# A change to a kernel

A Trainium2 kernel in raw Bass. Each change is traced through the code before it is run; then its result is given, and at the end why.

## The inputs

From the reference program:

~~~python
D_MODEL = 1024
BATCH = 1
SEQ = 128
DEPTH = 1
DEC_BATCH = 1
DEC_SEQ = 512
PAST_LEN = 256
GRID_W = 64
GLA_HEADS = 4
GLA_DK = 64
GLA_DV = 128
GLA_QK = GLA_HEADS * GLA_DK
GLA_V = GLA_HEADS * GLA_DV
GLA_LOWRANK = 16
GLA_GATE_NORM = 16.0
GLA_CHUNK = 64
NA_HEADS = 8
NA_HD = 64
NA_W = NA_HEADS * NA_HD
NA_WIN_ROWS = 8
NA_WIN_COLS = 16
D_FF = 2816
CONV_W = 3
EPS = 1e-6
Q_BLOCK = 128
IN_SIZES = (GLA_QK, GLA_QK, GLA_V, GLA_V, GLA_LOWRANK, GLA_LOWRANK, NA_W, NA_W, NA_W, D_MODEL, D_MODEL)
D_IN = sum(IN_SIZES)
kernel_name = 'hybrid_gla_natten_prefix_dit_step'
_drawn_inputs = setup_inputs
def setup_inputs(seed: int = 0) -> dict:
    key = jax.random.key(seed)
    ks = jax.random.split(key, 28)
    nrm = lambda kk, shape, s=1.0: jax.random.normal(kk, shape, jnp.float32) * s
    gain = lambda kk, shape: 1.0 + 0.02 * jax.random.normal(kk, shape, jnp.float32)
    L = DEPTH
    return {
        'x_prompt': nrm(ks[0], (BATCH, SEQ, D_MODEL)),
        'x_sample': nrm(ks[1], (DEC_BATCH, DEC_SEQ, D_MODEL)),
        'c': nrm(ks[2], (DEC_BATCH, D_MODEL)),
        'cache_na_k': nrm(ks[3], (DEC_BATCH, L, PAST_LEN, NA_HEADS, NA_HD)),
        'cache_na_v': nrm(ks[4], (DEC_BATCH, L, PAST_LEN, NA_HEADS, NA_HD)),
        'state_gla_fwd': nrm(ks[5], (DEC_BATCH, L, GLA_HEADS, GLA_DK, GLA_DV), 2.0),
        'state_gla_bwd': nrm(ks[6], (DEC_BATCH, L, GLA_HEADS, GLA_DK, GLA_DV), 2.0),
        'c_ctx': nrm(ks[7], (D_MODEL,)),
        'w_ada': nrm(ks[8], (L, D_MODEL, 6 * D_MODEL), 0.3 * D_MODEL ** -0.5),
        'b_ada': nrm(ks[9], (L, 6 * D_MODEL), 0.02),
        'g_norm_mix': gain(ks[10], (L, D_MODEL)),
        'w_in': nrm(ks[11], (L, D_MODEL, D_IN), D_MODEL ** -0.5),
        'w_alpha_fwd': nrm(ks[12], (L, GLA_LOWRANK, GLA_QK), GLA_LOWRANK ** -0.5),
        'b_alpha_fwd': nrm(ks[13], (L, GLA_QK), 0.1),
        'w_alpha_bwd': nrm(ks[14], (L, GLA_LOWRANK, GLA_QK), GLA_LOWRANK ** -0.5),
        'b_alpha_bwd': nrm(ks[15], (L, GLA_QK), 0.1),
        'g_gla_norm': gain(ks[16], (L, GLA_DV)),
        'g_q_norm': gain(ks[17], (L, NA_HD)),
        'g_k_norm': gain(ks[18], (L, NA_HD)),
        'rpb': nrm(ks[19], (L, NA_HEADS, 2 * NA_WIN_ROWS - 1, 2 * NA_WIN_COLS - 1), 0.1),
        'w_gla_o': nrm(ks[20], (L, GLA_V, D_MODEL), GLA_V ** -0.5),
        'w_na_o': nrm(ks[21], (L, NA_W, D_MODEL), NA_W ** -0.5),
        'w_out': nrm(ks[22], (L, D_MODEL, D_MODEL), D_MODEL ** -0.5),
        'g_norm_ffn': gain(ks[23], (L, D_MODEL)),
        'w_up': nrm(ks[24], (L, D_MODEL, 2 * D_FF), D_MODEL ** -0.5),
        'w_conv': nrm(ks[25], (L, CONV_W, 2 * D_FF), CONV_W ** -0.5),
        'b_conv': nrm(ks[26], (L, 2 * D_FF), 0.02),
        'w_down': nrm(ks[27], (L, D_FF, D_MODEL), D_FF ** -0.5),
    }
def setup_inputs(seed=0):
    import zlib
    import numpy as np
    out = dict(_drawn_inputs(seed))
    spreads = {}
    factors = {'cache_na_k': 8.0,
     'cache_na_v': 7.984,
     'state_gla_fwd': 8.0,
     'state_gla_bwd': 8.0,
     'g_gla_norm': 37.787,
     'g_q_norm': 8.0,
     'g_k_norm': 8.049,
     'rpb': 8.0,
     'w_na_o': 2.776,
     'g_norm_ffn': 8.0,
     'b_conv': 8.0}
    for name, (base, spread) in spreads.items():
        noise = np.random.default_rng([zlib.crc32(name.encode()), seed]).standard_normal(out[name].shape)
        drawn = base * np.exp(spread * noise) if base else spread * noise
        out[name] = __import__('jax').numpy.asarray(drawn.astype(out[name].dtype))
    for name, factor in factors.items():
        out[name] = (out[name] * factor).astype(out[name].dtype)
    return out
~~~

## The kernel

This version passes the check below. Parts that the changes do not touch are left out, as marked.

~~~python
from contextlib import ExitStack
import concourse.bass as bass
from concourse import mybir
P = 128
F32 = mybir.dt.float32
F32R = mybir.dt.float32r
U8 = mybir.dt.uint8
I32 = mybir.dt.int32
ACT = mybir.ActivationFunctionType
ALU = mybir.AluOpType
AX = mybir.AxisListType
D = 1024
NK = D // P
# ... lines 14 to 34 left out
C_POST = C_MG + 8
C_OUT = C_POST + 16
C_UP = C_OUT + 8
N_PLAIN = 2
C_WIN = C_UP + 2 * N_PLAIN
H_DOWN = C_WIN + 7 * (NF - N_PLAIN)
L_DOWN = C_WIN + 6 * (NF - N_PLAIN)
# ... lines 42 to 63 left out
OUT_BANK = {(0, 0): ("PJ", 0), (1, 0): ("PJ", 1), (2, 0): ("PA", 2), (0, 1): ("PA", 3), (1, 1): ("PJ", 2), (2, 1): ("PJ", 3),
            (3, 0): ("PA", 0), (3, 1): ("PA", 1), (4, 0): ("PJ", 1), (4, 1): ("PJ", 3)}
DOWN_BANK = {(0, 0): ("PA", 0), (1, 0): ("PA", 1), (2, 0): ("PA", 2), (3, 0): ("PA", 3), (4, 0): ("PJ", 0),
             (0, 1): ("PJ", 1), (1, 1): ("PJ", 2), (2, 1): ("PJ", 3), (3, 1): ("PA", 0), (4, 1): ("PA", 1)}
OUT_ORDER = [(0, 0), (1, 0), (2, 0), (0, 1), (1, 1), (2, 1), (3, 0), (4, 0), (3, 1), (4, 1)]
DOWN_ORDER = [(t, c) for c in range(2) for t in range(5)]
KEYS = [(0, 256), (64, 0), (192, 0), (256, 512)]
# ... lines 71 to 76 stand in the diff
                    g_mix, w_in, w_af, b_af, w_ab, b_ab, g_gla, g_q, g_k, rpb, w_gla_o, w_na_o, w_out,
                    g_ffn, w_up, w_conv, b_conv, w_down, tables, level_masks,
                    y_prompt, y_sample, new_k, new_v, new_sf, new_sb):
    with ExitStack() as ctx:
        base = 16512
        def at(name, offset, shape, dt=F32):
            return nc.alloc_sbuf_tensor_at(name, [P] + list(shape), dt, offset=base + offset)
        def sem(name):
            return ctx.enter_context(nc.semaphore(name))
# ... lines 86 to 95 left out
        RAW = 3712
        wraw = at("wraw", RAW, [2, 8, P])
        whi = at("whi", RAW + 8192, [2, 8, P], F32R)
        wlo = at("wlo", RAW + 16384, [2, 8, P], F32R)
        H = RAW + 24576
        h_hi = at("h_hi", H, [NK, TOK], F32R)
        h_lo = at("h_lo", H + 20480, [NK, TOK], F32R)
        R = H + 40960
        x_rows = at("x_rows", R + 25600, [NT, D])
        ada = [at(f"ada{g}", o, [NK, 4 * P]) for g, o in enumerate((H, R + 0, R + 46080, R + 62464))]
        mod_rows = at("mod_rows", R + 91232, [4, P])
        x_sq2 = at("x_sq2", R + 93280, [D])
        xT = at("xT", R + 107616, [NK, TOK])
        x_sq = at("x_sq", R + 87136, [D])
# ... lines 110 to 163 left out
        mix_hi = at("mix_hi", R + 0, [NK, TOK], F32R)
        mix_lo = at("mix_lo", R + 20480, [NK, TOK], F32R)
        ada_rest = at("ada_rest", R + 40960, [4, 2, 4 * P])
        rows_all = at("rows_all", R + 135296, [8, P])
        cond_rest = at("cond_rest", R + 65024, [NK, 32])
        rest_rows = at("rest_rows", R + 66048, [P])
        sn = at("sn", R + 57344, [TOK])
# ... lines 171 to 176 stand in the diff
        h2_t = at("h2_t", R + 114688, [2, TOK])
        x2_ss = at("x2_ss", R + 122624, [NT])
        x2_rs = at("x2_rs", R + 122656, [NT])
        x2 = at("x2", R + 123008, [NT, D])
        U_LEN = 648
        u_all = at("u_all", R + 0, [3, U_LEN])
        ua, ug = u_all[:, 0:2, :], u_all[:, 2, :]
# ... lines 184 to 207 left out
        act_late = at("act_late", H + 12288, [7, TOK], F32R)
        def raw_part(j, name):
            half, k0 = {"A11": (1, 0), "A12": (1, 4), "A21": (0, 0), "A22": (0, 4)}[name]
            return (wraw if j % 2 else raw_even)[:, half, k0:k0 + 4, :]
# ... lines 212 to 223 left out
        g2_rows = at("g2_rows", H, [2, D])
        down_diag = at("down_diag", H + 8192, [2, 4, P])
# ... lines 226 to 234 left out
        def first_rows(w):
            return w[:, 0, :, 0:32].unsqueeze(2).to_broadcast([P, 8, 4, 32])
# ... lines 237 to 252 left out
        def by_half(t):
            return t.rearrange("p (b n) -> p b n", b=2)
        tab_in = sem("tab_in")
        ones_in = sem("ones_in")
        x_in = [sem(f"x_in{i}") for i in range(3)]
        cvec_in, vec_in = sem("cvec_in"), sem("vec_in")
        past_in, mask_in = sem("past_in"), sem("mask_in")
        rpb_in = sem("rpb_in")
# ... lines 261 to 266 stand in the diff
        vec_ps, vec_done = sem("vec_ps"), sem("vec_done")
        cond_sg, cond_done, cvec_done = sem("cond_sg"), sem("cond_done"), sem("cvec_done")
        xt_ps, xt_cp_act, xt_cp_dve, x_sqd, x_sq2d, xn_set = (sem(n) for n in (
            "xt_ps", "xt_cp_act", "xt_cp_dve", "x_sqd", "x_sq2d", "xn_set"))
        kct_ps, kct_cp = sem("kct_ps"), sem("kct_cp")
        rows_set, mod_ps, mod_set, a1_set = sem("rows_set"), sem("mod_ps"), sem("mod_set"), sem("a1_set")
        rs_ln, rs_done = sem("rs_ln"), sem("rs_done")
        ht_set, hhi_set, hlo_set = sem("ht_set"), sem("hhi_set"), sem("hlo_set")
        bias8_set = sem("bias8_set")
        tile_ready, tile_freed = sem("tile_ready"), sem("tile_freed")
# ... lines 277 to 287 left out
            "og_sqd", "og_st", "og_ln", "og_rsd", "og_n", "og_g", "og_hid", "og_lod"))
        nvt_ps, nvt_cp, nv_stored = sem("nvt_ps"), sem("nvt_cp"), sem("nv_stored")
        bias_set, sqq_set, sqk_set, sq_ps, sq_ln, sq_rs, nqk_set, ko_ps, ko_cp, ko_stored = (sem(n) for n in (
            "bias_set", "sqq_set", "sqk_set", "sq_ps", "sq_ln", "sq_rs", "nqk_set", "ko_ps", "ko_cp", "ko_stored"))
        sc_ps, sc_mx, sc_cp, sc_exp, pt_ps, pt_cp, pv_ps, rin_set, weight_set, pv_cp, gate_cp = (sem(n) for n in (
            "sc_ps", "sc_mx", "sc_cp", "sc_exp", "pt_ps", "pt_cp", "pv_ps", "rin_set", "weight_set", "pv_cp", "gate_cp"))
        on_hi, on_lo = sem("on_hi"), sem("on_lo")
        mna_ps, bg_ps, bn_ps, sg_set, sn_set, t1_set, t2_set, mixf_set, mixhi_set, mixlo_set = (sem(n) for n in (
            "mna_ps", "bg_ps", "bn_ps", "sg_set", "sn_set", "t1_set", "t2_set", "mixf_set", "mixhi_set", "mixlo_set"))
        cond_again, ada2_used, ada2_rows, ada2_ps, ada2_cp, mod_all = (sem(n) for n in (
            "cond_again", "ada2_used", "ada2_rows", "ada2_ps", "ada2_cp", "mod_all"))
        out_ps, out_used, rows_zero, rows_kept, gate_out_done, g1_in, g2_in, gated, x2_set, x2_rsd = (sem(n) for n in (
            "out_ps", "out_used", "rows_zero", "rows_kept", "gate_out_done", "g1_in", "g2_in", "gated", "x2_set", "x2_rsd"))
        x2_rcp, x2n_set, x2_tr = (sem(n) for n in ("x2_rcp", "x2n_set", "x2_tr"))
        h2t_set, h2hi_set, h2lo_set, pad_set = (sem(n) for n in ("h2t_set", "h2hi_set", "h2lo_set", "pad_set"))
        pair_in = [sem("pair_in0"), sem("pair_in1")]
        up_ps, sum_set, pooled_set, s2_low, ev_set, add_set, tap_set, conv_step, silu_set, prod_set, acthi_set, actlo_set = (sem(n) for n in (
            "up_ps", "sum_set", "pooled_set", "s2_low", "ev_set", "add_set", "tap_set", "conv_step", "silu_set", "prod_set", "acthi_set", "actlo_set"))
        dn_ps, dn_done, y_set = sem("dn_ps"), sem("dn_done"), sem("y_set")
        w_in_v = w_in[0].rearrange("(k p) n -> p k n", p=P)
        w_ada_v = w_ada[0].rearrange("(k p) n -> p k n", p=P)
        w_go_v = w_gla_o[0].rearrange("(k p) n -> p k n", p=P)
        w_no_v = w_na_o[0].rearrange("(k p) n -> p k n", p=P)
        w_out_v = w_out[0].rearrange("(k p) n -> p k n", p=P)
        w_up_v = w_up[0].rearrange("(k p) n -> p k n", p=P)
        w_dn_v = w_down[0].rearrange("(k p) n -> p k n", p=P)
        xs_v = x_sample[0].rearrange("(t p) d -> p t d", p=P)
        ys_v = y_sample[0].rearrange("(t p) d -> p t d", p=P)
        gate_dram = nc.dram_tensor("gate_dram", [2, 2, D], F32).ap()
        block = ctx.enter_context(nc.Block())
        @block.sync
        def _(sp):
            def chunk(slot, n, src, col, free, k=8, src2=None):
                if free is not None:
                    sp.wait_ge(lo_done, free)
                    sp.sem_inc(slot_freed, 1)
                if src2 is None:
                    sp.dma_start(wraw[:, slot, 0:4, :], src[:, n:n + 4, bass.ds(col, P)]).then_inc(raw_in[slot], 16)
                    sp.dma_start(wraw[:, slot, 4:k, :], src[:, n + 4:n + k, bass.ds(col, P)]).then_inc(raw_in[slot], 16)
                else:
                    sp.dma_start(wraw[:, slot, 0:4, :], src[:, 0:4, bass.ds(col, P)]).then_inc(raw_in[slot], 16)
                    sp.dma_start(wraw[:, slot, 4:8, :], src2[:, 0:4, bass.ds(col, P)]).then_inc(raw_in[slot], 16)
            def ada_piece(at_, q):
                return w_ada_v[:, 2 * q:2 * q + 2, at_:at_ + 4 * P] if isinstance(at_, int) else \
                    w_ada_v[:, 2 * q:2 * q + 2, bass.ds(at_, 4 * P)]
            sp.dma_start(ident[:, :], tables[:, 0:128]).then_inc(tab_in, 16)
# ... lines 334 to 336 left out
            def ada_group(g):
                for part in range(2):
                    at_ = part * D + g * 256
# ... lines 340 to 371 left out
            for a in range(4):
                ada_rest_piece(a, ADA_FIRST * P)
            sp.wait_ge(rows_zero, 1)
            for r in range(2):
                sp.dma_start(rows_all[r:r + 97:32, :, :], b_ada[0][ADA_FIRST * P:].rearrange("(j a n) -> a j n", a=4, n=P))\
                  .then_inc(aside_in, 16)
            def merge_loads(j, last=False):
                chunk(0, 0, w_go_v, j * 128 + P, j * 2 + (C_POST + 2), src2=w_no_v)
                for h in range(2):
                    sp.wait_ge(ada2_used, j * 2 + (h + 1))
                    sp.sem_inc(slot_freed, 1)
                    for a in (2 * h, 2 * h + 1):
                        ada_rest_piece(a, j * 512 + (ADA_FIRST + 4) * P)
                if not last:
                    chunk(1, 0, w_in_v, j * 128 + (IN_MNA + 2 * P), j * 2 + (C_POST + 3))
            with sp.Fori(0, NK - 2) as j:
                merge_loads(j)
            merge_loads(NK - 2, last=True)
            def wide_chunk(g, n, src, after, slot):
                c, q = n // (src.shape[1] // 2), n % (src.shape[1] // 2)
                if after:
                    sp.wait_ge(lo_done, g - 1)
                for k in range(2):
                    sp.dma_start(wide(wraw[:, slot, :, :])[:, k, :], src[:, 2 * q + k, c * 512:(c + 1) * 512])\
                      .then_inc(raw_in[slot], 16)
            def gate_out(g, at_):
                for v in range(2):
                    sp.dma_start(gate_dram[g, v].rearrange("(c a n) -> a c n", c=2, a=4), rows_all[v:v + 97:32, at_:at_ + 2, :])\
                      .then_inc(gate_out_done, 16)
            def gate_to_all(g, rows, done):
                sp.wait_ge(gate_out_done, 32 * (g + 1))
# ... lines 403 to 418 stand in the diff
                    sp.dma_start(x2[:, 3, :], xs_v[:, 3, :]).then_inc(x_in[1], 16)
                    sp.dma_start(x2[:, 4, :], x_prompt[0]).then_inc(x_in[1], 16)
            for j in range(N_PLAIN):
                chunk(1, 0, w_up_v, j * P, j * 2 + C_UP - 1)
                chunk(0, 0, w_up_v, j * P + D_FF, j * 2 + C_UP)
            for j in range(N_PLAIN, NF):
                if j == 2:
                    sp.wait_ge(x2_tr, NK + 4)
                    sp.wait_ge(h2lo_set, NK)
                elif j == 3:
                    sp.wait_ge(lo_done, C_WIN)
                else:
                    sp.wait_ge(lo_done, C_WIN + LOWS["A12", j - 2])
                if j == NF - 1:
                    for k in range(2):
                        sp.dma_start(first_raw[k][:, :], w_dn_v[:, k, 0:512]).then_inc(aside_in, 16)
                for at_, names in ((j * P, ("A11", "A12")), (j * P + D_FF, ("A21", "A22"))):
                    for half, name in enumerate(names):
                        sp.dma_start(raw_part(j, name), w_up_v[:, 4 * half:4 * half + 4, at_:at_ + P]).then_inc(pair_in[j % 2], 16)
            for n in range(1, N_DOWN):
                if n < 3:
                    sp.wait_ge(lo_done, C_WIN + LOWS["A12", NF - 1])
                wide_chunk(L_DOWN + n, n, w_dn_v, n >= 3, n % 2 ^ 1)
                if n == 4:
                    sp.wait_ge(up_ps, 2 * N_PLAIN + PRODUCTS["P2", NF - 1])
                    gate_to_all(1, g2_rows, g2_in)
        @block.gpsimd
        def _(pool):
            def lo(slot, ready, k=8):
                pool.wait_ge(hi_done, ready)
                pool.tensor_tensor(wlo[:, slot, 0:k, :], wraw[:, slot, 0:k, :],
                                   whi[:, slot, 0:k, :].bitcast(F32), ALU.subtract).then_inc(lo_done, 1)
            pool.wait_ge(xn_set, NT)
            pool.wait_ge(hi_done, 1)
            pool.tensor_tensor(fourfold(wlo), first_rows(wraw), fourfold(whi).bitcast(F32), ALU.subtract).then_inc(lo_done, 1)
            lo(1, 2)
            pool.wait_ge(hi_done, 3)
            pool.tensor_tensor(third_lo[:, :, :], wraw[:, 0, :, :], third_hi[:, :, :].bitcast(F32), ALU.subtract).then_inc(lo_done, 1)
# ... lines 457 to 463 left out
            for q in range(ROWS):
                src = rpb[0, :, ROWS - 1 - q:2 * ROWS - 1 - q, :].unsqueeze(0).to_broadcast([GC, NH, ROWS, 31])
# ... lines 466 to 499 left out
            def table(j, lo_at, src, col):
                for r in range(2):
                    ins = pool.tensor_tensor(bias[:, r, lo_at:lo_at + NEAR].rearrange("p (c r) -> p c r", r=ROWS),
                                             bias8[:, 2 * j + r, src:src + NEAR].rearrange("p (c r) -> p c r", r=ROWS),
                                             window[:, col:col + 2 * GC].unsqueeze(2).to_broadcast([P, 2 * GC, ROWS]), ALU.add)
                ins.then_inc(bias_set, 1)
            def lo_in_parts(slot, ready):
                pool.wait_ge(hi_done, ready)
                for k in range(0, NK, 2):
                    ins = pool.tensor_tensor(wlo[:, slot, k:k + 2, :], wraw[:, slot, k:k + 2, :],
                                             whi[:, slot, k:k + 2, :].bitcast(F32), ALU.subtract)
                ins.then_inc(lo_done, 1)
# ... lines 512 to 522 left out
                    pool.wait_ge(sc_mx, 10 * j - 2)
                table(j, 2 * NEAR, 0, 5 * GC)
                if j:
                    lo_in_parts(0, j * 2 + C_MG + 2)
            with pool.Fori(0, NK) as j:
                lo(1, j * 2 + C_POST + 1)
                lo(0, j * 2 + C_POST + 2)
            lo(1, C_OUT + 1)
# ... lines 531 to 538 stand in the diff
            def first_tokens(k0):
                span = slice(0, 3 * P)
                for k in range(k0, k0 + 4):
                    ins = pool.tensor_tensor(h2f[:, k, span], h_hi[:, k, span].bitcast(F32), h_lo[:, k, span].bitcast(F32), ALU.add)
                ins.then_inc(pooled_set, 1)
            def pair1_low(slot):
                pool.wait_ge(hi_done, C_UP + 4 - slot)
                pool.tensor_tensor(pair1_lo[:, slot, :, :], wraw[:, slot, :, :], pair1_hi[:, slot, :, :].bitcast(F32), ALU.subtract)\
                    .then_inc(lo_done, 1)
            pool.wait_ge(out_used, 4)
            pair1_low(1)
            pair1_low(0)
            pool.wait_ge(x2_set, 2 * NT)
# ... lines 552 to 555 left out
            def unit_low(j, name, guard=None):
                if not N_PLAIN <= j < NF:
                    return
                pool.wait_ge(hi_done, C_WIN + HIGHS[name, j])
                if guard is not None:
                    pool.wait_ge(sum_set, SUMS[guard, j])
                pool.tensor_tensor(unit_lo[name], value_of(j, name), unit_hi[name].bitcast(F32), ALU.subtract).then_inc(lo_done, 1)
# ... lines 563 to 577 left out
            for n in range(N_DOWN):
                if n == 0:
                    pool.wait_ge(hi_done, H_DOWN + 1)
# ... lines 581 to 583 left out
                    ins.then_inc(lo_done, 1)
# ... lines 585 to 587 left out
        def _(pe):
            def project(slot, ready, hi, lo, ps, pair, k0=0, k1=8, w0=0, start=True, stop=True, done=None, whi=whi, wlo=wlo):
                if ready is not None:
                    pe.wait_ge(lo_done, ready)
                for k in range(k0, k1):
                    for b in range(2):
                        out = ps[:, (2 * pair + b) * BANK:(2 * pair + b) * BANK + HALF]
                        tok = slice(b * HALF, (b + 1) * HALF)
                        pe.matmul(out, whi[:, slot, w0 + k, :], hi(k)[:, tok], start=start and k == k0, stop=False)
                        pe.matmul(out, whi[:, slot, w0 + k, :], lo(k)[:, tok], start=False, stop=False)
                    for b in range(2):
                        out = ps[:, (2 * pair + b) * BANK:(2 * pair + b) * BANK + HALF]
                        tok = slice(b * HALF, (b + 1) * HALF)
                        mm = pe.matmul(out, wlo[:, slot, w0 + k, :], hi(k)[:, tok], start=False, stop=stop and k == k1 - 1)
                if done is not None:
                    mm.then_inc(done, 1)
# ... lines 604 to 634 left out
            def first_tile(n, k):
                pe.wait_ge(hlo_set, k + 1)
                if k == 0:
                    pe.wait_ge(lo_done, n + 1)
                done = tile_ready if k == NK - 1 else None
                if n == 2:
                    project(0, None, hh, hl, PA, 0, k0=k, k1=k + 1, start=k == 0, stop=k == NK - 1, done=done,
                            whi=third_hi[:, :, :].unsqueeze(1), wlo=third_lo[:, :, :].unsqueeze(1))
                else:
                    project(n, None, hh, hl, PJ, n, k0=k, k1=k + 1, start=k == 0, stop=k == NK - 1, done=done)
# ... lines 645 to 664 left out
            project(1, 4, hh, hl, PJ, 1, done=tile_ready)
# ... lines 666 to 671 left out
            project(0, 5, hh, hl, PJ, 0, done=tile_ready)
# ... lines 673 to 687 left out
            project(1, 6, hh, hl, PJ, 1, done=tile_ready)
            gate_pair(1)
            with pe.Fori(0, 3) as i:
                for b in range(2):
                    pe.wait_ge(tile_freed, i * 2 + (b + 5))
                    project(b, i * 2 + (b + 7), hh, hl, PJ, b, done=tile_ready)
            pe.wait_ge(tile_freed, 11)
            project(0, 13, hh, hl, PJ, 0, done=tile_ready)
# ... lines 696 to 734 left out
            def attention_tile(a, k0=0, k1=NK):
# ... lines 736 to 740 left out
                project(n % 2, n + 1 if k0 == 0 else None, hh, hl, PJ, attention_pair(a), k0=k0, k1=k1, start=k0 == 0,
                        stop=k1 == NK, done=tile_ready if k1 == NK else None)
# ... lines 743 to 877 left out
            def gate_part(s):
# ... lines 879 to 885 left out
                project((b + 1) % 2, C_MG + n + 1 if k0 == 0 else None, hh, hl, PJ, 0, k0=k0, k1=k1,
                        start=k0 == 0, stop=k1 == 8, done=tile_ready if k1 == 8 else None)
# ... lines 888 to 912 left out
            def merge(at, first=False):
                if not first:
                    pe.wait_ge(sn_set, at(1, 0))
                project(1, at(2, C_POST + 1), hh, hl, PJ, 0, k1=3 if first else NK, stop=not first, done=None if first else mna_ps)
                if first:
                    values(19)
                    project(1, None, hh, hl, PJ, 0, k0=3, start=False, done=mna_ps)
# ... lines 920 to 925 left out
                project(0, at(2, C_POST + 2), lambda k: og_hi[:, k, :], lambda k: og_lo[:, k, :], PJ, 1, k1=4, done=bg_ps)
# ... lines 927 to 930 left out
                def attended(k0, k1):
                    project(0, None, lambda k: ona_hi[:, k, :], lambda k: ona_lo[:, k, :], PA, 0, k0=k0, k1=k1, w0=4,
                            start=k0 == 0, stop=k1 == 4, done=bn_ps if k1 == 4 else None)
# ... lines 934 to 955 left out
            def out_chunk(n, tiles):
                c, q = n // 4, n % 4
                if n < 2:
                    w_hi, w_lo = wide(whi[:, (C_OUT + n) % 2, :, :]), wide(wlo[:, (C_OUT + n) % 2, :, :])
                else:
                    w_hi, w_lo = (out_w[:, n - 2, x, :].rearrange("p (k n) -> p k n", k=2) for x in range(2))
                for t in tiles:
# ... lines 963 to 965 left out
                    if q == 3:
                        mm.then_inc(out_ps, 1)
                if q != 3 and len(tiles) == 2:
                    mm.then_inc(out_used, 1)
            pe.wait_ge(sn_set, NK)
            pe.wait_ge(ada2_rows, NK)
            for n in range(8):
                pe.wait_ge(lo_done, C_OUT + n + 1)
# ... lines 974 to 980 left out
            pe.wait_ge(x2_set, 2)
# ... lines 982 to 993 left out
            def one_half(slot, pair, b, k0, k1, done=None):
                out = PJ[:, (2 * pair + b) * BANK:(2 * pair + b) * BANK + HALF]
                tok = slice(b * HALF, (b + 1) * HALF)
                for k in range(k0, k1):
                    pe.matmul(out, whi[:, slot, k, :], h_hi[:, k, tok], start=k == 0, stop=False)
                    pe.matmul(out, whi[:, slot, k, :], h_lo[:, k, tok], start=False, stop=False)
                    mm = pe.matmul(out, wlo[:, slot, k, :], h_hi[:, k, tok], start=False, stop=k == NK - 1)
                if done is not None:
                    mm.then_inc(done, 1)
            pe.wait_ge(lo_done, C_UP + 1)
            pe.wait_ge(h2lo_set, NK)
            one_half(1, 0, 0, 0, NK)
            pe.wait_ge(lo_done, C_UP + 2)
# ... lines 1007 to 1020 left out
            project(1, C_UP + 3, hh, hl, PA, 0, done=up_ps, whi=pair1_hi, wlo=pair1_lo)
            project(0, C_UP + 4, hh, hl, PA, 1, done=up_ps, whi=pair1_hi, wlo=pair1_lo)
# ... lines 1023 to 1027 left out
            def product(name, j, operand_at):
# ... lines 1029 to 1041 left out
                else:
                    pe.wait_ge(lo_done, C_WIN + LOWS[OF[name], j])
# ... lines 1044 to 1060 left out
            for n in range(N_DOWN):
                c, q = n // 11, n % 11
                pe.wait_ge(lo_done, L_DOWN + n + 1)
                if c == 0:
                    pe.wait_ge(actlo_set, 2 * q + 2)
                slot = n % 2 ^ 1
                w_hi, w_lo = (wide(w) for w in ((whi[:, slot, :, :], wlo[:, slot, :, :]) if n else (first_hi, first_lo)))
                for t in range(NT) if n else (4, 0, 1, 2, 3):
# ... lines 1069 to 1072 left out
                    for k in range(2):
                        a_hi, a_lo = (x.unsqueeze(1) for x in (act_high(2 * q + k), act_low(2 * q + k)))
# ... lines 1075 to 1085 left out
        def _(act):
            def on_constant():
                act.wait_ge(const_set, 4)
            def hi(slot, loaded):
                act.wait_ge(raw_in[slot], loaded * 32)
                act.activation(whi[:, slot, :, :], wraw[:, slot, :, :], ACT.Copy).then_inc(hi_done, 1)
# ... lines 1092 to 1116 left out
            act.activation(x_rs[:, :], x_ss[:, :], ACT.Ln, bias=eps[:, :], scale=1.0 / D).then_inc(rs_ln, 1)
            act.wait_ge(rs_ln, 1)
            act.activation(x_rs[:, :], x_rs[:, :], ACT.Exp, scale=-0.5).then_inc(rs_done, 1)
            act.wait_ge(raw_in[0], 32)
            act.activation(fourfold(whi), first_rows(wraw), ACT.Copy).then_inc(hi_done, 1)
            for t in (0, 1, 3):
                if t == 3:
                    hi(1, 1)
                act.wait_ge(xt_ps, t + 1)
                act.activation(xT[:, :, t * P:(t + 1) * P], x_bank(t).rearrange("p (f n) -> p f n", n=P), ACT.Copy)\
                   .then_inc(xt_cp_act, 1)
            for k in range(NK):
                act.wait_ge(ht_set, k + 1)
                act.activation(h_hi[:, k, :], h_t[:, k % 2, :], ACT.Copy).then_inc(hhi_set, 1)
                if k == 1:
                    act.wait_ge(raw_in[0], 64)
                    act.activation(third_hi[:, :, :], wraw[:, 0, :, :], ACT.Copy).then_inc(hi_done, 1)
                if k == 3:
                    act.dma_start(level_mask[:, :, :].bitcast(I32), level_masks).then_inc(mask_in, 16)
            def gla_tile(n, slot, loaded):
                hi(slot, loaded)
                act.activation(by_half(U[:, n - 1, :]), halves(PA if n == 2 else PJ, slot), ACT.Copy).then_inc(tile_freed, 1)
# ... lines 1139 to 1151 left out
            act.activation(by_half(z[0:64, :]), halves(PJ, 0)[0:64], ACT.Copy).then_inc(tile_freed, 1)
            for n in (2, 3, 4, 5):
                act.wait_ge(tile_ready, n + 1)
                gla_tile(n, n % 2, (n + 2) // 2 + 1)
                if n == 3:
                    act.wait_ge(kct_ps, 1)
                    act.activation(kcT[:, :, :].rearrange("p a b -> p (a b)"), PA[:, 0:1024], ACT.Copy).then_inc(kct_cp, 1)
                if n >= 4:
                    log_gates(n - 4)
            with act.Fori(0, 3) as i:
                for b in range(2):
                    act.wait_ge(tile_ready, i * 2 + (b + 7))
                    hi(b, i + 5)
                    act.activation(by_half(U[:, bass.ds(i * 2 + (b + 5), 1), :].rearrange("p a n -> p (a n)")), halves(PJ, b), ACT.Copy)\
# ... lines 1166 to 1176 left out
            for a in range(12):
# ... lines 1178 to 1184 left out
                act.activation(grouped[:, 0:5], ps[:, 0, :].rearrange("p (r g c) -> p r g c", g=4, c=GC), ACT.Copy)
                act.activation(grouped[:, 5:8], ps[:, 1, 0:192].rearrange("p (r g c) -> p r g c", g=4, c=GC), ACT.Copy)
                act.activation(dst[:, SAMPLE:TOK], ps[:, 1, 192:HALF], ACT.Copy).then_inc(tile_freed, 1)
                hi(n % 2, (n + 2) // 2 + 1)
# ... lines 1189 to 1202 left out
            for t0 in (0, 2, 4):
                for r in range(2):
                    nt = min(2, NT - t0)
                    act.wait_ge(o_ps, g + 1)
                    act.activation(o_v[:, r, t0:t0 + nt], PA[:, (g % 4) * BANK:(g % 4) * BANK + nt * 256]
                                   .rearrange("p (t dt n) -> p t dt n", dt=2, n=P), ACT.Copy).then_inc(o_cp, 1)
# ... lines 1209 to 1219 left out
            def gla_hi(hd):
                act.wait_ge(og_g, hd + 1)
                act.activation(og_hi[:, hd, :], oT[:, hd, :], ACT.Copy).then_inc(og_hid, 1)
# ... lines 1223 to 1241 left out
            def values_out(s):
# ... lines 1243 to 1249 left out
                if i < 4:
                    act.activation(ona[:, 0:SAMPLE].rearrange("p (r g c) -> p g r c", g=4, c=GC)[:, i],
                                   o.rearrange("p (c r) -> p r c", r=ROWS), ACT.Copy).then_inc(pv_cp, 1)
                else:
                    act.activation(ona[:, SAMPLE:TOK], o, ACT.Copy).then_inc(pv_cp, 1)
            on_constant()
            for s in range(21):
                i = s % 5
                if 1 <= s <= 20:
                    n = NEAR + PAST if (s - 1) % 5 < 4 else P
                    act.wait_ge(pt_ps, s)
                    act.activation(pT[:, :, 0:n], PJ[:, 2 * BANK:4 * BANK].rearrange("p (r n) -> p r n", r=2)[:, :, 0:n], ACT.Copy)\
                       .then_inc(pt_cp, 1)
                if s < 20:
# ... lines 1264 to 1272 left out
                    if i in (2, 4):
# ... lines 1274 to 1278 left out
                        act.activation(by_half(sg[:, n, :]), halves(PJ, 0), ACT.Copy).then_inc(gate_cp, 1)
                        hi((b + 1) % 2, n // 2 + 14 + b)
                if s == 20:
                    act.wait_ge(ko_ps, 1)
                    act.activation(k_out[:, :], PA[:, 2 * BANK:3 * BANK], ACT.Copy).then_inc(ko_cp, 1)
# ... lines 1284 to 1292 left out
                if s >= 5 and i == 0:
                    act.wait_ge(pv_cp, s)
                    act.activation(ona_hi[:, s // 5 - 1, :], ona[:, :], ACT.Copy).then_inc(on_hi, 1)
            with act.Fori(0, NK) as j:
# ... lines 1297 to 1299 left out
                act.wait_ge(mna_ps, j + 1)
                hi(1, j + 18)
                act.wait_ge(t2_set, j)
                act.activation(by_half(sn[:, :]), halves(PJ, 0), ACT.Sigmoid).then_inc(sn_set, 1)
                act.wait_ge(bn_ps, j + 1)
                hi(0, j + 19)
                on_constant()
                act.wait_ge(mixf_set, j + 1)
                act.activation(mix_hi[:, bass.ds(j, 1), :], t1[:, :].unsqueeze(1), ACT.Copy).then_inc(mixhi_set, 1)
            act.wait_ge(ko_stored, 16)
# ... lines 1310 to 1317 stand in the diff
                if t >= 3:
                    act.wait_ge(x2_tr, NK)
                act.activation(xn[:, t % 3, :], x2[:, t, :], ACT.Square, accum_out=x2_ss[:, t:t + 1]).then_inc(x2_rsd, 1)
                act.wait_ge(x2_rsd, 2 * t + 1)
                act.activation(x2_rs[:, t:t + 1], x2_ss[:, t:t + 1], ACT.Sqrt, bias=eps[:, :], scale=1.0 / D).then_inc(x2_rsd, 1)
            act.wait_ge(mixlo_set, NK)
            for n in range(2, 8):
                wide_hi(n)
# ... lines 1326 to 1336 stand in the diff
                act.activation(h_hi[:, k, 0:384], h2_t[:, k % 2, 0:384], ACT.Identity, bias=mod[:, 3 * NK + k, 0:1]).then_inc(h2hi_set, 1)
                if k == 4:
                    act.wait_ge(out_ps, 2 * NT - 2)
                    pair1_high(1)
                    pair1_high(0)
            for t in (3, 4):
                token_rstd(t, None)
            for k in range(NK):
                act.wait_ge(h2t_set, NK + k + 1)
                act.activation(h_hi[:, k, 384:TOK], h2f[:, k, 384:TOK], ACT.Copy).then_inc(h2hi_set, 1)
# ... lines 1347 to 1350 left out
            def t_high(n):
                act.wait_ge(h2t_set, 2 * NK + n + 1)
                if n < 3:
                    act.activation(T_hi[:, n], T_val[:, n], ACT.Copy).then_inc(h2hi_set, 1)
                else:
                    act.wait_ge(up_ps, 2 * N_PLAIN)
                    act.activation(h_hi[:, 0:4, HALF:TOK], h2f[:, 4:8, 0:HALF], ACT.Copy).then_inc(h2hi_set, 1)
            def near_out(u, ps, done):
                return act.activation(u[:, 1:1 + HALF], ps, ACT.Copy)
            def far_out(u, ps):
                act.activation(u[:, 1 + HALF:1 + SAMPLE], ps[:, 0:SAMPLE - HALF], ACT.Copy)
                return act.activation(u[:, 2 + SAMPLE:2 + TOK], ps[:, SAMPLE - HALF:HALF], ACT.Copy)
# ... lines 1363 to 1393 left out
            def unit_high(j, name, user):
# ... lines 1395 to 1403 left out
                act.activation(unit_hi[name], value_of(j, name), ACT.Copy).then_inc(hi_done, 1)
            def taken(j):
                if not N_PLAIN <= j < NF:
                    return
                act.wait_ge(up_ps, 2 * N_PLAIN + PRODUCTS["P1", j])
                act.wait_ge(conv_step, 4 * (j - 2) + 4)
                act.activation(ua[:, j % 2, 1:1 + HALF], product_bank(PRODUCTS["P1", j] - 1), ACT.Copy).then_inc(ev_set, 1)
            def first_in_high():
                act.wait_ge(aside_in, 64)
                for k in range(2):
                    ins = act.activation(wide(first_hi)[:, k, :], first_raw[k][:, :], ACT.Copy)
# ... lines 1415 to 1421 stand in the diff
                    act.wait_ge(lo_done, C_WIN + LOWS["A12", NF - 2])
                act.wait_ge(prod_set, k + 1)
                act.activation(act_high(k), prod[:, k, :], ACT.Copy).then_inc(acthi_set, 1)
            t_high(0)
            plain_out(0, 0)
            plain_out(0, 1)
            on_constant()
# ... lines 1429 to 1501 left out
        def _(dve):
            def bc(ap, shape):
                return ap.to_broadcast(shape)
# ... lines 1505 to 1543 left out
            def modulation_of(g):
# ... lines 1545 to 1547 left out
                dve.tensor_tensor(mod[:, NK + f:NK + f + 2, :], columns[:, 2:4, :],
                                  bc(vec[:, 0, V_GMIX + f:V_GMIX + f + 2].unsqueeze(2), [P, 2, 2]), ALU.mult).then_inc(mod_set, 1)
                dve.tensor_tensor(mod[:, f:f + 2, :], columns[:, 0:2, :],
                                  bc(vec[:, 0, V_BADA + f:V_BADA + f + 2].unsqueeze(2), [P, 2, 2]), ALU.add).then_inc(mod_set, 1)
                dve.wait_ge(mod_set, 2 * g + 1)
                dve.wait_ge(cvec_done, 2)
                dve.tensor_tensor(a1[:, f:f + 2, :], mod[:, NK + f:NK + f + 2, :], bc(offset[:, f:f + 2].unsqueeze(2), [P, 2, 2]),
# ... lines 1555 to 1613 left out
            def args(n):
# ... lines 1615 to 1618 left out
                if n < N_LEVEL:
# ... lines 1620 to 1624 left out
                    def border(y):
                        v = y[:, :, w:w + P - w + 1:2 * w] if pairs > 1 else y[:, :, w:w + 1]
                        return v.unsqueeze(3).to_broadcast(sh)
                    q = lv[:, 0:2, :].rearrange("p d (t a b c) -> p (d t) a b c", t=NT, b=2, c=w)
                    k = lv[:, 2:4, :].rearrange("p d (t a b c) -> p (d t) a b c", t=NT, b=2, c=w)
                    def later(y, first):
                        if pairs == 1:
                            return y[:, :, first:first + w].unsqueeze(2)
# ... lines 1633 to 1650 left out
            def score_copy(n):
                for g, t0 in enumerate((0, 2, 4)):
                    for r in range(2):
                        nt = min(2, NT - t0)
                        dve.wait_ge(lv_ps, 6 * n + 2 * g + r + 1)
                        dve.copy_predicated(
                            A[:, r, t0:t0 + nt, :, :].rearrange("p t d n -> p (t d) n"),
                            bc(level_mask[:, n, :].unsqueeze(1), [P, 2 * nt, P]),
# ... lines 1659 to 1774 left out
            dve.memset(rows_all[:, :, :], 0.0).then_inc(rows_zero, 1)
            with dve.Fori(0, NK) as j:
# ... lines 1777 to 1779 left out
                dve.tensor_tensor(rows_all[:, bass.ds(j, 1), :], PA[:, 1024:1024 + P].unsqueeze(1), rows_all[:, bass.ds(j, 1), :],
                                  ALU.add).then_inc(rows_kept, 1)
# ... lines 1782 to 1788 left out
                dve.tensor_tensor(mod[:, bass.ds(j * 4 + ADA_FIRST, 4), :], PA[:, 1536:1544].rearrange("p (a c) -> p a c", c=2),
                                  bc(vec[:, 0, bass.ds(j * 4 + (V_BADA + ADA_FIRST), 4)].unsqueeze(2), [P, 4, 2]), ALU.add)\
                   .then_inc(ada2_cp, 1)
                dve.wait_ge(bn_ps, j + 1)
# ... lines 1793 to 1798 left out
                dve.tensor_tensor(mix_lo[:, bass.ds(j, 1), :], t1[:, :].unsqueeze(1),
# ... lines 1800 to 1804 left out
            dve.tensor_tensor(a2[:, :, :], a2[:, :, :], bc(vec[:, 0, V_GFFN:V_GFFN + NK].unsqueeze(2), [P, NK, 2]),
                              ALU.mult).then_inc(mod_all, 1)
            dve.wait_ge(mod_all, 2)
            def residual(e, done, bank, t, c, rows, tmp, out_set):
                v = t // 4
                dve.tensor_tensor(tmp, psum(*bank), rows[:, v, c * 512:(c + 1) * 512], ALU.mult).then_inc(gated, 1)
                dve.wait_ge(gated, done + e + 1)
                x_ = x2[:, t, c * 512:(c + 1) * 512]
                dve.tensor_tensor(x_, x_, tmp, ALU.add).then_inc(out_set, 1)
            def out_residual(e):
                dve.wait_ge(out_ps, e + 1)
                if e >= 2:
                    dve.wait_ge(x2_set, e - 1)
                residual(e, 0, OUT_BANK[OUT_ORDER[e]], *OUT_ORDER[e], g1_rows,
                         row_diag[:, e % 2, :, :].rearrange("p a n -> p (a n)"), x2_set)
            def scaled(t):
                dve.wait_ge(x2_rsd, 2 * t + 2)
                dve.reciprocal(x2_rs[:, t:t + 1], x2_rs[:, t:t + 1]).then_inc(x2_rcp, 1)
                dve.wait_ge(x2_rcp, t + 1)
                dve.tensor_scalar(xn[:, t % 3, :], x2[:, t, :], x2_rs[:, t:t + 1], None, ALU.mult).then_inc(x2n_set, 1)
            dve.wait_ge(g1_in, 16)
            dve.wait_ge(x_in[0], 16 + 16)
            for e in range(5):
                out_residual(e)
            scaled(0)
            out_residual(5)
            scaled(1)
            scaled(2)
            def h2_low(n, spans):
                k = n % NK
                dve.wait_ge(h2hi_set, n + 1)
# ... lines 1836 to 1890 left out
            def gate_product(j):
                dve.wait_ge(silu_set, j + 1)
                dve.wait_ge(conv_step, 4 * j + 4)
                if j == NF - 1:
                    dve.wait_ge(lo_done, L_DOWN + 1)
# ... lines 1896 to 1913 left out
            def second_low(j):
# ... lines 1915 to 1917 left out
                dve.wait_ge(hi_done, C_WIN + HIGHS["S2", j])
# ... lines 1919 to 2005 left out
                    far_sum("C12", c, "P3", tmp[:, :], ua[:, c % 2, :])
                fourth_sum(c + 1)
                if c == NF - 1:
                    act_low_part(2)
                elif c < NF:
                    conv(c, 1)
            for k in range(4, 10):
                act_low_part(k)
            for k in range(10, NF):
                act_low_part(k)
            dve.wait_ge(g2_in, 16)
            for e in range(2 * NT):
                dve.wait_ge(dn_done, e + 1)
                if e >= 2:
                    dve.wait_ge(y_set, e - 1)
                residual(e, 2 * NT, DOWN_BANK[DOWN_ORDER[e]], *DOWN_ORDER[e], g2_rows,
                         down_diag[:, e % 2, :, :].rearrange("p a n -> p (a n)"), y_set)
_INS = ["x_prompt", "x_sample", "c", "cache_na_k", "cache_na_v", "state_gla_fwd", "state_gla_bwd", "c_ctx", "w_ada",
        "b_ada", "g_norm_mix", "w_in", "w_alpha_fwd", "b_alpha_fwd", "w_alpha_bwd", "b_alpha_bwd", "g_gla_norm",
        "g_q_norm", "g_k_norm", "rpb", "w_gla_o", "w_na_o", "w_out", "g_norm_ffn", "w_up", "w_conv", "b_conv", "w_down"]
_OUTS = [(1, CONTEXT, D), (1, SAMPLE, D), (1, 1, CONTEXT, NH, HD), (1, 1, CONTEXT, NH, HD),
# ... lines 2027 to 2068 left out
~~~

## The check

Each version is built for the chip and then run in the instruction-level simulator with its race detector on. The run must end, and the outputs must be finite and agree with the reference within bounds. A version can fail by a data race, a semaphore race, a deadlock, NaN or inf, wrong values, a read of memory that it has not written, or a refusal by the build. The simulator fills memory that was never written with NaN and refuses most reads of bytes that still belong to an earlier tile.

## Change 1, to the kernel above

~~~diff
--- before.py
+++ after.py
@@ -71,6 +71,7 @@
 NEAR = 2 * P
 NV_TILES = [0, 128, 256, 384, 512, 192, 64, 320]
 NV_AHEAD = 6
+N_ASIDE = 4
 GATE_K = [(0, 0, 3), (0, 3, 5), (0, 5, 8), (1, 0, 4), (1, 4, 8)]
 N_LEVEL = 8
 def hybrid_dit_step(nc, x_prompt, x_sample, c, cache_k, cache_v, state_f, state_b, c_ctx, w_ada, b_ada,
@@ -171,6 +172,7 @@
         t1 = at("t1", R + 59904, [TOK])
         t2 = at("t2", R + 62464, [TOK])
         out_w = at("out_w", R + 40960, [6, 2, D], F32R)
+        out_raw = at("out_raw", H + 24576, [N_ASIDE, 2, D // 2])
         g1_rows = at("g1_rows", R + 90112, [2, D])
         row_diag = at("row_diag", R + 98304, [2, 4, P])
         xn = at("xn", R + 102400, [3, D])
@@ -261,6 +263,7 @@
         ada_in = [sem(f"ada_in{i}") for i in range(4)]
         ada_ps = sem("ada_ps")
         raw_in = [sem("raw_in0"), sem("raw_in1")]
+        out_in = sem("out_in")
         aside_in = sem("aside_in")
         hi_done, lo_done, slot_freed = sem("hi_done"), sem("lo_done"), sem("slot_freed")
         const_set = sem("const_set")
@@ -403,16 +406,22 @@
                 sp.dma_start(rows[:, :, :], gate_dram[g].unsqueeze(0).to_broadcast([P, 2, D])).then_inc(done, 16)
             sp.wait_ge(rows_kept, 2)
             gate_out(0, 0)
-            for n in range(8):
+            for n in range(2):
                 wide_chunk(C_OUT + n, n, w_out_v, True, (C_OUT + n) % 2)
-                if n == 2:
-                    sp.wait_ge(bn_ps, NK)
-                    gate_to_all(0, g1_rows, g1_in)
-                if n == 4:
+            sp.wait_ge(mna_ps, NK)
+            for n in range(2, 2 + N_ASIDE):
+                for k in range(2):
+                    sp.dma_start(out_raw[:, n - 2, k, :], w_out_v[:, 2 * (n % 4) + k, n // 4 * 512:(n // 4 + 1) * 512])\
+                      .then_inc(out_in, 16)
+            sp.wait_ge(bn_ps, NK)
+            gate_to_all(0, g1_rows, g1_in)
+            for n in range(6, 8):
+                sp.wait_ge(lo_done, C_OUT + n - 5)
+                wide_chunk(C_OUT + n, n, w_out_v, False, (C_OUT + n) % 2)
+                if n == 7:
                     sp.wait_ge(t1_set, NK)
                     sp.wait_ge(ko_stored, 16)
                     sp.dma_start(x2[:, 0:3, :], xs_v[:, 0:3, :]).then_inc(x_in[0], 16)
-                if n == 7:
                     sp.wait_ge(rows_kept, NK)
                     gate_out(1, 6)
                     sp.wait_ge(gate_out_done, 64)
@@ -531,8 +540,9 @@
             lo(0, C_OUT + 2)
             for n in range(2, 8):
                 g = C_OUT + n
+                raw = out_raw[:, n - 2, :, :] if n < 2 + N_ASIDE else wraw[:, g % 2, :, :]
                 pool.wait_ge(hi_done, g + 1)
-                pool.tensor_tensor(out_w[:, n - 2, 1, :].unsqueeze(1), wraw[:, g % 2, :, :].rearrange("p k n -> p (k n)").unsqueeze(1),
+                pool.tensor_tensor(out_w[:, n - 2, 1, :].unsqueeze(1), raw.rearrange("p k n -> p (k n)").unsqueeze(1),
                                    out_w[:, n - 2, 0, :].bitcast(F32).unsqueeze(1), ALU.subtract).then_inc(lo_done, 1)
             lo(1, C_UP + 1)
             lo(0, C_UP + 2)
@@ -1310,8 +1320,13 @@
             act.preload_act_table_set("sqrt_and_others")
             def wide_hi(n):
                 g = C_OUT + n
-                act.wait_ge(raw_in[g % 2], (g // 2 + 1) * 32)
-                act.activation(out_w[:, n - 2, 0, :], wraw[:, g % 2, :, :].rearrange("p k n -> p (k n)"), ACT.Copy).then_inc(hi_done, 1)
+                if n < 2 + N_ASIDE:
+                    act.wait_ge(out_in, 32 * (n - 1))
+                    raw = out_raw[:, n - 2, :, :]
+                else:
+                    act.wait_ge(raw_in[g % 2], (g // 2 + 1 - N_ASIDE // 2) * 32)
+                    raw = wraw[:, g % 2, :, :]
+                act.activation(out_w[:, n - 2, 0, :], raw.rearrange("p k n -> p (k n)"), ACT.Copy).then_inc(hi_done, 1)
             def token_rstd(t, done):
                 e = {0: 4, 1: 5, 2: 6, 3: 9, 4: 10}[t]
                 act.wait_ge(x2_set, e)
@@ -1326,11 +1341,11 @@
             for t in range(3):
                 token_rstd(t, None)
             act.wait_ge(out_used, 1)
-            hi(1, 29)
+            hi(1, 29 - N_ASIDE // 2)
             act.wait_ge(out_used, 2)
-            hi(0, 30)
+            hi(0, 30 - N_ASIDE // 2)
             def pair1_high(slot):
-                act.wait_ge(raw_in[slot], ((C_UP + 3 - slot) // 2 + 1) * 32)
+                act.wait_ge(raw_in[slot], ((C_UP + 3 - slot) // 2 + 1 - N_ASIDE // 2) * 32)
                 act.activation(pair1_hi[:, slot, :, :], wraw[:, slot, :, :], ACT.Copy).then_inc(hi_done, 1)
             for k in range(NK):
                 act.wait_ge(h2t_set, k + 1)
@@ -1415,7 +1430,7 @@
                 ins.then_inc(hi_done, 1)
             def wide_in(n):
                 slot = n % 2 ^ 1
-                act.wait_ge(raw_in[slot], ((C_WIN + n) // 2 + 1 - slot) * 32)
+                act.wait_ge(raw_in[slot], ((C_WIN + n) // 2 + 1 - slot - N_ASIDE // 2) * 32)
                 act.activation(whi[:, slot, :, :], wraw[:, slot, :, :], ACT.Copy).then_inc(hi_done, 1)
             def act_high_part(k):
                 if k < 3:
~~~

### Trace

1. The hunks in order.
 - `N_ASIDE = 4`: a new constant.
 - `out_raw` at `H + 24576`, `[4, 2, 512]` F32: a new SBUF view.
 - `out_in`: one new semaphore.
 - sync queue: chunks 0 and 1 stay in `wraw`. Chunks 2 to 5 go to `out_raw` after `mna_ps`. Chunks 6 and 7 go to `wraw` with new waits, and the `g1_rows` and `x2` loads move.
 - gpsimd: the low part takes its source from `out_raw` for n = 2..5.
 - scalar `wide_hi`: waits on `out_in` or on a reduced `raw_in` count.
 - `hi(1, ..)`, `hi(0, ..)`, `pair1_high`, `wide_in`: `raw_in` counts lowered by 2 loads.

2. Bytes of `out_raw`. Each chunk is 2 * 512 * 4 = 4096 B, and four make 16384 B, so the view is H+24576 to H+40960. `h_lo` starts at H+20480 and holds 8 * 640 * 4 = 20480 B, so it ends at H+40960. The new view lies wholly inside `h_lo`, and no space is added. Can a load overwrite `h_lo` while the PE reads it? The merge's `project(1, ..., hh, hl, ...)` signals `mna_ps` on its last matmul. `sp.wait_ge(mna_ps, NK)` therefore follows the eighth such product. The Trainium skill's TensorE page says matmuls start and complete in program order, so earlier `h_lo` products have ended too. The later merge products printed read `og_hi`/`og_lo` and `ona_hi`/`ona_lo`. This overlap closes at `sp.wait_ge(mna_ps, NK)`.

3. Can `h_lo` be rewritten while `out_raw` is still read? `h2_low` waits `h2hi_set`, which scalar raises after all `wide_hi` calls and after tokens 0..2 are normalised. Those tokens need column half 1, such as (0, 1), whose output needs q == 3 of c = 1, which is n = 7. PE waits `lo_done` at `C_OUT + n + 1`, so gpsimd has finished reading chunks 2..5. The chain through `out_ps`, `x2_set` and the later steps closes it.

4. Constants for the counts. `hi(1, 29)` is the load of chunk C_UP in slot 1, and `g // 2 + 1 = 29` with g odd gives C_UP = 57. Hence C_OUT = 49, C_POST = 33, C_WIN = 61. In the merge, `hi(1, j + 18)` appears to disagree with 33 // 2 + 1 = 17. It comes after `mna_ps` of j and converts the next chunk, g = 35 + 2j, which gives 18 + j. At j = 7 it converts chunk 49, and `hi(0, 26)` converts chunk 50. The counts agree.

5. `raw_in` after the change. Slot 1: chunk 49 makes 25 loads. Chunk 55 (n = 6) makes 26, and `55 // 2 + 1 - 2 = 26`. Chunk 57 makes 27, and `hi(1, 27)` matches. `pair1_high(1)`: 59 // 2 + 1 - 2 = 28 matches. Slot 0: chunk 50 makes 26, chunk 56 makes 27 (29 - 2), chunk 58 makes 28, chunk 60 makes 29 (31 - 2). `wide_in(1)`: slot 0, 62 // 2 + 1 - 2 = 30. `wide_in(2)`: slot 1, 63 // 2 + 1 - 1 - 2 = 29. All printed waits match the loads.

6. Reuse of `wraw`. n = 6 waits `lo_done >= C_OUT + 1` = 50, the low part of chunk 49 in slot 1. n = 7 waits 51, the low part of chunk 50 in slot 0. Each low part waited for its high part, so both readers are finished. The following `chunk(1, ..., C_UP - 1)` waits 56, the low part of chunk 55. `chunk(0, ..., C_UP)` waits 57, that of chunk 56. All closed.

7. Is there a cycle of waits? Chunk 49 waits `lo_done >= 48`, supplied by chunk 47, converted by scalar in merge trip 6. The PE's eighth mna product needs only earlier chunks. `mna_ps` = 8 lets scalar run `hi(1, 25)`, whose load precedes the new wait in the sync queue. `bn_ps` = 8 needs no load after it. Chunks 6 and 7 need only `lo_done` 50 and 51, which do not depend on `g1_in`. No cycle appears.

8. `x2[:, 0:3, :]` now loads after n = 7. It still waits `t1_set >= NK` and `ko_stored >= 16`, and `bn_ps >= NK` precedes it. The old place also implied `lo_done >= C_OUT + 3`, hence `mixlo_set >= NK`. The range is R+123008 to R+135296, while the printed mix, `sn`, `t1` and `t2` ranges end by R+65024. The tensors of lines 110 to 163 are left out, so no finding is drawn. `x2[:, 3, :]` starts at R+135296, on `rows_all`, and still follows `gate_out_done >= 64`.

9. Indices and shapes. For n = 5 the source is `w_out_v[:, 2 * 1 + k, 512:1024]`, as `wide_chunk` computes with q = 1, c = 1. `raw.rearrange("p k n -> p (k n)")` gives 1024 elements in both branches, equal to `out_w[:, n - 2, x, :]`. Writer and readers use the same index n - 2. Scalar and gpsimd may both read SBUF.

10. The new semaphore. The sync engine runs, with no wait inside the two loops,
 `sp.dma_start(out_raw[:, n - 2, k, :], ...).then_inc(out_in, 16)`
 for n = 2..5 and k = 0, 1. That is eight DMAs in flight, total 8 * 16 = 128. Scalar waits `out_in >= 32 * (n - 1)`: 32, 64, 96, 128. Does 32 show that the two DMAs of chunk 2 have landed?
 The Trainium skill's "DMA: Bandwidth & Descriptors" page says a DMA's 16 increments come from engines that finish independently, and that completion is not FIFO per issuing engine. It warns that a wait on a semaphore shared by in-flight DMAs can pass on a later DMA's early increments. Here 32 may consist of, say, 12 + 12 from chunk 2 and 8 from chunk 3, with part of chunk 2 absent. The same holds for 64 and 96. Only 128 is unambiguous.

11. Does anything else order it? Scalar's `act.wait_ge(mixlo_set, NK)` concerns the merge, not these loads. Nothing printed makes sync wait for scalar between chunks 2 and 5; the `lo_done` wait that formerly spaced the loads is gone for them. For contrast, `raw_in[slot]` receives its next pair only after `lo_done` of the previous chunk, so scalar has already passed that count. `gate_out_done` at 32 is likewise safe, because the second `gate_out` is issued after the first wait. The suspicion stands.

12. Consequence. The wait `out_in >= 32` can be met by different sets of increments. It does not depend on values: eight unordered increments with an intermediate wait are there on every schedule. A read of `out_raw` before arrival would return old `h_lo` bytes, but that follows from the same ambiguous wait.

13. Weighing: byte ranges, counts, slot reuse and wait cycles close in what is printed. The fault met first is the shared `out_in` with waits at 32, 64 and 96 while later DMAs are in flight. With the race detector on, the forecast is a semaphore race at the first `wide_hi` wait.

Verdict before the run: it fails with a semaphore race (chance of passing: 7 in 100).

### Result

The version failed with a semaphore race.

~~~text
SemaphoreRace: Activation (I-7897) waits for semaphore $117 out_in >= 32, which can be met by SP (I-405) (incremented it to 16), SP (I-406) (incremented it to 32) and also by SP (I-411) (incremented it to 112), SP (I-412) (incremented it to 128): on hardware the wait may pass after either.
~~~

## Trying a fix

Step 10 found this: eight SP DMAs share `out_in`, so `out_in >= 32` can be met by I-405 and I-406 or by the later I-411 and I-412. The waits at 64 and 96 have the slip too; only 128 proves any chunk landed.

~~~diff
--- before.py
+++ after.py
@@ -1322,5 +1322,5 @@
                 g = C_OUT + n
                 if n < 2 + N_ASIDE:
-                    act.wait_ge(out_in, 32 * (n - 1))
+                    act.wait_ge(out_in, 32 * N_ASIDE)
                     raw = out_raw[:, n - 2, :, :]
                 else:
~~~

All four waits become `out_in >= 128`, the full sum of eight DMAs, so no increment is left uncounted. Sync issues all eight after `mna_ps` without waiting for scalar, so no cycle arises, and no semaphore or byte is added. The `raw_in` counts stay correct. The remaining risk is a hidden data race: `out_raw` or the moved `x2` loads may meet a tensor whose lines are left out. That risk is moderate. Chance of passing: 83 in 100.

The patched version passed the check.

The pass confirms that waits for the full 128 remove the race. The patch cures the fault but adds more order than needed: the conversion of chunk 2 now also waits for chunks 3 to 5, so its overlap with their loads is given up. The aside loads stay as the change made them. The data race that the forecast feared did not show; the patched version was not run on a chip.

## Why change 1 failed

The deciding rule is the Trainium skill's DMA page: completion is not FIFO per issuing engine, and DMAs in flight on one semaphore can fill a count with one another's increments. Before the change, `wide_chunk(..., True, ...)` waited for `lo_done` first, reached only after scalar had passed that slot's earlier `raw_in` count. A chip would be at risk too: the page reports stale data on trn2 from this pattern.

The trace in hindsight. The forecast of a semaphore race was right. Steps 10 and 11 decided it and hold: the first found the shared count, the second excluded other ordering. The counts of steps 4 to 6 recompute, among them C_OUT = 49, C_UP = 57, 26 loads for chunk 55 and 30 for `wide_in(1)`. Step 8 left its layout doubt to left-out lines. The patched version keeps the aside loads, the `mna_ps` wait and the moved `x2` load, and it passes, so for the simulator the doubts of steps 2, 3, 7 and 8 are settled.

To carry over. When loads are moved to buffers of their own and lose the wait that spaced them, check each intermediate count on their shared semaphore. When several DMAs that nothing orders are in flight on one semaphore, a wait on it for less than their full total does not show that a particular one has landed; a semaphore for each buffer would let each wait stand alone.
